# A change to a kernel

A Trainium2 kernel in raw Bass. Each change is traced through the code before it is run; then its result is given, and at the end why.

## The inputs

From the reference program:

~~~python
D_MODEL = 1024
BATCH = 1
SEQ = 256
DEPTH = 2
GRID_W = 64
CTX_LEN = 256
EPS = 1e-6
N_HEADS = 8
HEAD_DIM = 64
V_DIM = 2 * HEAD_DIM
QK_W = N_HEADS * 2 * HEAD_DIM
ATTN_W = N_HEADS * V_DIM
ROPE_HALF = HEAD_DIM // 2
ROPE_BASE = 10000.0
Q_BLOCK = 128
POOL_SIZES = (2, 4, 8, 16)
N_POOL_GROUPS = 4
POOL_W = D_MODEL
POOL_G = POOL_W // N_POOL_GROUPS
CONV_W = D_MODEL
CONV_K = 3
N_BRANCH = 3
N_MOD = 6
N_KEYS = 128
N_EXPERTS = N_KEYS * N_KEYS
PEER_HEADS = 8
PEER_TOPK = 16
PEER_QDIM = 256
PEER_HALF = PEER_QDIM // 2
PEER_CHUNK = 128
Q_OFF = 0
K_OFF = Q_OFF + QK_W
V_OFF = K_OFF + QK_W
POOL_OFF = V_OFF + ATTN_W
CIN_OFF = POOL_OFF + POOL_W
CB_OFF = CIN_OFF + CONV_W
CC_OFF = CB_OFF + CONV_W
GATE_OFF = CC_OFF + CONV_W
IN_W = GATE_OFF + N_BRANCH * D_MODEL
RET_HEADS = (3 * D_MODEL // 8) // HEAD_DIM
MOBA_HEADS = (3 * D_MODEL // 8) // HEAD_DIM
CONV_GROUPS = (D_MODEL // 4) // HEAD_DIM
RET_WIDTH = RET_HEADS * HEAD_DIM
MOBA_WIDTH = MOBA_HEADS * HEAD_DIM
def setup_inputs(seed=0):
    out = dict(first_inputs(seed))
    for name, value in second_inputs(seed + 1).items():
        if name != "x":
            out[name + "_2"] = value
    return out
def setup_inputs(seed=0):
    import zlib
    import numpy as np
    out = dict(_drawn_inputs(seed))
    spreads = {}
    factors = {'q_norm_g': 4.801,
     'k_norm_g': 4.751,
     'attn_norm_g': 3.327,
     'pool_scale': 2.853,
     'ffn1_norm_2': 4.408,
     'mix_norm_2': 2.769,
     'conv_b_2': 3.161,
     'conv_ln_g_2': 34.615,
     'conv_ln_b_2': 31.696,
     'ffn2_norm_2': 5.445,
     'final_norm_2': 7.434}
    for name, (base, spread) in spreads.items():
        noise = np.random.default_rng([zlib.crc32(name.encode()), seed]).standard_normal(out[name].shape)
        drawn = base * np.exp(spread * noise) if base else spread * noise
        out[name] = __import__('jax').numpy.asarray(drawn.astype(out[name].dtype))
    for name, factor in factors.items():
        out[name] = (out[name] * factor).astype(out[name].dtype)
    return out
~~~

## The kernel

This version passes the check below. Parts that the changes do not touch are left out, as marked.

~~~python
import math
from contextlib import ExitStack
import numpy as np
# ... lines 4 to 9 stand in the diff
ACT = mybir.ActivationFunctionType
X = mybir.AxisListType.X
D = 1024
TX = 256
KD = 8
NH = 8
EPS = 1e-6
POOL_OFF = 3072
CIN_OFF = 4096
CB_OFF = 5120
CC_OFF = 6144
GATE_OFF = 7168
DFF = 2816
FB = DFF // 128
# ... lines 24 to 30 left out
class Tok:
    def __init__(self, sem, need=False, count=0):
        self.sem, self.need, self.count = sem, need, count
class Engine:
    def __init__(self, sem):
        self.sem, self.ops, self.last = sem, [], None
# ... lines 37 to 39 left out
        self.last = tok
# ... lines 41 to 50 left out
        for _, _, _, _, tok, inc in self.ops:
# ... lines 52 to 56 left out
        for after, fn, args, kw, tok, inc in self.ops:
# ... lines 58 to 75 left out
class Slot:
    def __init__(self, ap, sem=None):
        self.ap, self.sem, self.count, self.free, self.held = ap, sem, 0, [], False
class Ring:
    def __init__(self, slots):
        self.slots, self.n = slots, 0
    def take(self):
        s = self.slots[self.n % len(self.slots)]
        self.n += 1
        return self.take() if s.held else s
def constants():
    t = np.arange(TX)
    ident = np.eye(128, dtype=np.float32)
    inv = (10000.0 ** (-np.arange(16, dtype=np.float64) / 16)).astype(np.float32)
    rows, cols = (t // 64).astype(np.float32), (t % 64).astype(np.float32)
    ang = np.concatenate([rows[:, None] * inv, cols[:, None] * inv], -1).astype(np.float64)
    rope = np.stack([np.cos(ang), np.sin(ang)], 1).astype(np.float32)
    pool = np.zeros((4, TX, TX), np.float32)
    for g, w in enumerate((2, 4, 8, 16)):
        lo, hi = w // 2, w - 1 - w // 2
# ... lines 96 to 102 left out
    mask = np.zeros((128, 256), np.float32)
# ... lines 104 to 106 left out
    misc = np.concatenate([ret, moba, np.arange(16)]).astype(np.float32)[None, :]
    return {
        "k_ident": ident,
        "k_rope": rope.reshape(TX, 64),
        "k_pool": pool.reshape(4 * TX, TX),
        "k_decay": decay.astype(np.float32).reshape(6 * TX, TX),
        "k_mask": mask,
        "k_misc": misc,
    }
def build(nc, I, out, taps=None):
    ctx = ExitStack()
    with ctx:
        def sb(name, shape, dt=F32):
            return ctx.enter_context(nc.sbuf_tensor(name, shape, dt))
        def sem(name):
            return ctx.enter_context(nc.semaphore(name))
        PE, AC, DV, SP, PO = (Engine(sem(f"s_{n}")) for n in ("pe", "act", "dve", "sp", "pool"))
        mm, tr = nc.tensor.matmul, nc.tensor.transpose
        act, copy = nc.scalar.activation, nc.scalar.copy
# ... lines 126 to 132 stand in the diff
            return BIG[:, at:at + b * D].rearrange("p (b n) -> p b n", b=b)
        class Place:
            pass
        first = Place()
        first.XT, first.QT, first.KT = by_col(0, 512), by_col(4096, 512), by_col(8192, 512)
        first.VV, first.MM, first.UU = by_tok(12288, 4), by_tok(16384, 4), by_tok(4096, 4)
        first.PL, first.CV, first.XC = first.KT, first.QT, first.XT
        second = Place()
        second.XT, second.QT, second.KT = by_col(0, 256), by_col(2048, 256), by_col(4096, 512)
        second.VV, second.MM, second.UU = by_tok(16384, 4), by_tok(12288, 2), by_tok(8192, 2)
        second.PL, second.CV, second.XC = by_col(10240, 256), by_col(8192, 256), by_col(10240, 256)
        second.AT, second.G0 = by_tok(8192, 2), by_tok(24576, 2)
# ... lines 145 to 167 stand in the diff
        gat = Ring([Slot(gbuf[:, i * 1024:(i + 1) * 1024], sem(f"s_g{i}")) for i in range(NG)])
        big = Ring([Slot(gbuf[:, i * 1024:(i + 1) * 1024]) for i in range(3)])
        tmp = Ring([Slot(gbuf[:, i * 512:(i + 1) * 512]) for i in range(6, 2 * NG)])
        wide = Ring([Slot(gbuf[:, i * 512:(i + 1) * 512]) for i in range(2 * NG)])
        side = Ring([Slot(sc[:, i * 512:(i + 1) * 512]) for i in range(4)] +
                    [Slot(BIG[:, 10240 + i * 512:10240 + (i + 1) * 512]) for i in range(4)])
        side4 = Ring(side.slots[0:4])
        sideb = Ring([Slot(BIG[:, 24576 + i * 1024:24576 + (i + 1) * 1024]) for i in range(2)])
        sts = Ring([Slot(st[:, i * 16:(i + 1) * 16]) for i in range(8)])
        small = [Slot(None, sem("s_small0"))]
        def new_small():
            small.append(Slot(None, sem(f"s_small{len(small)}")))
        def tap(name, ap, after):
            if taps is not None:
                s = Slot(None, sem("tap_" + name))
                d = nc.dram_tensor("tap_" + name, list(ap.shape), ap.dtype, kind="ExternalOutput").ap()
                taps.append(("tap_" + name, SP.dma(nc.sync.dma_start, s, d, ap, after=after)))
# ... lines 185 to 188 left out
        def fence():
            at = edge()
            for e in (PE, AC, DV):
                e.wait(at)
            return at
# ... lines 194 to 198 left out
        def load_small(dst, src, after=()):
            return SP.dma(nc.sync.dma_start, small[-1], dst, src, after=after)
        def load_w(src, rows, n):
            s = ring.take()
            dst = s.ap[:, 0:rows * n].rearrange("p (k n) -> p k n", k=rows)
            tok = SP.dma(nc.sync.dma_start, s, dst, src.rearrange("(k p) n -> p k n", p=128), after=s.free)
            return s, dst, tok
        def bc(ap, shape):
            return ap.to_broadcast(shape)
        t_id = load_small(ident[:, :], I["k_ident"])
        load_small(rope[:, :, :, :].rearrange("p b c f -> p b (c f)"),
                   I["k_rope"].rearrange("(b p) c -> p b c", p=128))
        load_small(mask[:, :], I["k_mask"])
        load_small(misc[:, :], I["k_misc"].to_broadcast([128, 56]))
        xr = I["x"].rearrange("a (b p) n -> p (a b) n", p=128)
        cr = I["ctx"].rearrange("a (b p) n -> p (a b) n", p=128)
        load_small(H[:, 0:2, :], xr)
        load_small(H[:, 2:4, :], cr)
        rows = sc[:, 0:1024]
        t_x = None
        for r0, n, src in ((0, 2, I["norm1_g"]), (2, 2, I["norm2_g"]), (4, 2, I["ffn1_norm_2"]), (6, 2, I["mix_norm_2"]),
                           (8, 2, I["ffn2_norm_2"]), (10, 1, I["c"]), (11, 1, I["c_ctx"].rearrange("(a n) -> a n", a=1)),
                           (12, 3, I["conv_w"][0]), (15, 3, I["conv_w"][1])):
            t_x = load_small(rows[r0:r0 + n, :], src)
# ... lines 223 to 229 stand in the diff
            t = PE(tr, b.ap[:, k * 18:(k + 1) * 18], rows[0:18, k * 128:(k + 1) * 128], ident[0:18, 0:18],
                   after=t_x)
        t_cols = AC(copy, cols[:, :, :], b.ap[:, 0:144].rearrange("p (k r) -> p k r", k=8), after=t)
        t1 = AC(act, cs[:, :, :], cols[:, :, CC:CC + 2], ACT.Sigmoid, after=t_cols)
        b.free = [t_cols]
        t_cs = DV(tt, cs[:, :, :], cs[:, :, :], cols[:, :, CC:CC + 2], ALU.mult, after=t1)
        t = DV(vcopy, posr, pos, after=t_x)
        b = ps.take()
        t = PE(tr, b.ap[:, 0:2], posr, ident[0:2, 0:2], after=t)
        t = DV(vcopy, posf[:, :], b.ap[:, 0:2], after=t)
        b.free = [t]
        for b2 in range(2):
            a0, a1 = ang[:, b2, 0, :], ang[:, b2, 1, :]
            t = DV(ts, a0, misc[:, 0:40], posf[:, b2:b2 + 1], None, ALU.mult, after=t)
            t = DV(ts, a1, a0, 1.0 / (2 * math.pi), MAGIC, ALU.mult, ALU.add, after=t)
            t = DV(ts, a1, a1, -MAGIC, None, ALU.add, after=t)
            for c in (TWO_PI_A, TWO_PI_B, TWO_PI_C):
                t = DV(stt, a0, a1, -c, a0, ALU.mult, ALU.add, after=t)
# ... lines 248 to 250 left out
            t = DV(ts, a1, a1, -1.0, HALF_PI, ALU.mult, ALU.add, after=t)
            t = AC(act, a0, a0, ACT.Sin, after=t)
            t = AC(act, a1, a1, ACT.Sin, after=t)
        t_ang = t
        def rstd(dst, ss, n, after):
            t = DV(ts, dst, ss, 1.0 / n, EPS, ALU.mult, ALU.add, after=after)
            t = AC(act, dst, dst, ACT.Sqrt, after=t)
            return DV(recip, dst, dst, after=t)
        def square_sum(tb, n, after):
            b = ps.take()
            t = AC(act, b.ap, H[:, tb, n * 512:(n + 1) * 512], ACT.Square, accum_out=ssq[:, tb, n:n + 1],
# ... lines 262 to 268 stand in the diff
            r = v.ap[:, 0:hi - lo]
            t = DV(tt, r, ssq[:, lo:hi, 0], ssq[:, lo:hi, 1], ALU.add, after=[sums, v.free, h_ready])
            for tb in tbs:
                t_ss[tb], t_rs[tb] = [], t
            t_r = rstd(r, r, D, t)
            for tb in tbs:
                s = (bufs or big).take()
                dg = s.ap[:, 0:128]
                t = DV(ts, dg, ident[:, :], v.ap[:, tb - lo:tb - lo + 1], None, ALU.mult, after=[t_r, s.free])
                v.free = [t]
                yield
                for half in range(2):
                    b = ps.take()
                    for j in range(4):
                        k = half * 4 + j
                        t2 = PE(mm, b.ap[:, j * 128:(j + 1) * 128], H[:, tb, k * 128:(k + 1) * 128], dg,
                                start=True, stop=True, after=[t, b.free, h_ready])
                    ev = []
                    yield
                    for j in range(4):
                        k = half * 4 + j
                        o, i = XT[:, k, (tb - t0) * 128:(tb - t0 + 1) * 128], b.ap[:, j * 128:(j + 1) * 128]
                        if half:
                            if shift is None:
                                ev.append(DV(ts, o, i, scale(k, tb), None, ALU.mult, after=t2))
                            else:
                                ev.append(DV(ts, o, i, scale(k, tb), shift(k, tb), ALU.mult, ALU.add, after=t2))
                        elif shift is None:
# ... lines 297 to 302 stand in the diff
        def gemm(bank, parts, after):
            n = len(parts)
            for i, (l, r) in enumerate(parts):
                t = PE(mm, bank, l, r, start=(i == 0), stop=(i == n - 1), after=after if i == 0 else ())
            return t
        def evac_copy(i, dst, src, after):
            if i % 2:
                return DV(vcopy, dst, src, after=after)
            return AC(copy, dst, src, after=after)
        def modulation(l, at, out):
            mrow = BIG[0:2, 4096:4096 + 6144]
            new_small()
            t_b = load_small(mrow, I["b_mod"][l:l + 1, :].to_broadcast([2, 6144]), after=at)
            for n in range(12):
                s, w, tw = load_w(I["w_mod"][l][:, n * 512:(n + 1) * 512], 8, 512)
                b = ps.take()
                t = gemm(b.ap[0:2, :], [(cs[:, k, :], w[:, k, :]) for k in range(8)], [tw, t_cs, b.free])
# ... lines 320 to 344 left out
        def head_norm(b, t_b, nh, w, gain, dst, after=(), bufs=None):
# ... lines 346 to 375 left out
        def qkv(l, L, XT, ns, tbs, t_xt, toks, bufs, t0=0):
            wl = I["w_in"][l]
# ... lines 378 to 388 left out
            for n in ns:
                s, w, tw = load_w(wl[:, n * 512:(n + 1) * 512], 8, 512)
                for tb in tbs:
# ... lines 392 to 408 left out
                    src = s1
                    yield
                    if tb < 2:
# ... lines 412 to 416 left out
                        src = s2
# ... lines 418 to 421 left out
        def attention(l, L, t_in):
            QT, KT, VV, MM = L.QT, L.KT, L.VV, L.AT
            hand_over(wide)
            def scores(u):
                u.v = sts.take()
                u.e, ts_ = [], []
                bs = []
# ... lines 429 to 441 left out
            def combine(u):
                v, (e0, e1), nk = u.v, u.e, u.nk
                t = DV(recip, v.ap[:, 2:4], v.ap[:, 2:4], after=u.t)
                t0 = DV(tt, v.ap[:, 3:4], v.ap[:, 3:4], lam[:, l:l + 1], ALU.mult, after=[t, t_lam])
# ... lines 446 to 469 left out
            def norm(qb, t):
# ... lines 471 to 479 left out
                t = DV(tt, m3, m3, bc(arow[:, :].unsqueeze(1), [128, 8, 128]), ALU.mult, after=[t, t_qkg])
            units = []
            for qb in (range(4) if l == 0 else range(2)):
                for h in range(NH):
                    u = Place()
                    u.qb, u.h, u.k0 = qb, h, 0 if qb < 2 else 256
                    u.nk = 512 - u.k0
                    units.append(u)
            arow8 = Slot(sc[:, 0:1024])
            arow8.free = edge()
            n = len(units)
            for i in range(n + 3):
                for lag, stage in ((0, scores), (2, turn), (3, values), (1, combine)):
# ... lines 493 to 499 stand in the diff
            NT = ntb * 128
            ns = ntb // 2
            wl = I["w_in"][l]
            ups = []
            for n in range(2):
                s, w, tw = load_w(wl[:, POOL_OFF + n * 512:POOL_OFF + (n + 1) * 512], 8, 512)
                for tb in range(ntb):
                    b = ps.take()
                    t = gemm(b.ap, [(XT[:, k, tb * 128:(tb + 1) * 128], w[:, k, :]) for k in range(8)],
                             [tw, t_xt, b.free])
                    yield
                    t2 = evac_copy(0, UU[:, tb, n * 512:(n + 1) * 512], b.ap, [t, at])
                    b.free = [t2]
                    ups.append(t2)
                s.free = [t]
            s, w, tw = load_w(I["k_pool"], 8, 256)
# ... lines 516 to 531 left out
            for hh in range(2):
# ... lines 533 to 535 left out
                for j in range(4):
                    cb = hh * 4 + j
                    bs = []
# ... lines 539 to 566 left out
            for n in range(2):
                nn = slice(n * 512, (n + 1) * 512)
                for br in range(3):
                    s, w, tw = load_w(wl[:, GATE_OFF + br * 1024 + n * 512:GATE_OFF + br * 1024 + (n + 1) * 512], 8, 512)
                    if br == 1:
                        s2, w2, _ = load_w(I["pool_w"][l].rearrange("g c d -> (g c) d"), 8, 256)
                        scale = s2.ap[:, 2048:3072]
# ... lines 574 to 577 left out
                    for tb in range(ntb):
                        tk = slice(tb * 128, (tb + 1) * 128)
# ... lines 580 to 618 left out
        def mixer_end(l, L, t_gate):
            XT, MM = L.XT, L.MM
# ... lines 621 to 623 left out
            xts = []
# ... lines 625 to 643 left out
        def project(wt, XT, tbs, xts, l, t_gate):
            hts = []
            for n in range(2):
                nn = slice(n * 512, (n + 1) * 512)
                s, w, tw = load_w(wt[:, nn], 8, 512)
                g, tg = None, None
                for tb in tbs:
                    if tb % 2 == 0 and t_gate is not None:
                        g, tg = gate_to_sb(l, 2, n, tb // 2, t_gate)
                    b = ps.take()
                    t = gemm(b.ap, [(XT[:, k, tb * 128:(tb + 1) * 128], w[:, k, :]) for k in range(8)],
                             [tw, xts, b.free])
                    s.free = [t]
                    if t_gate is None:
                        t = DV(tt, H[:, tb, nn], b.ap, H[:, tb, nn], ALU.add, after=t)
                        b.free = [t]
                    else:
                        m = tmp.take()
                        t = DV(tt, m.ap, b.ap, g.ap, ALU.mult, after=[t, tg, m.free])
                        b.free = [t]
                        g.free = [t]
                        t = DV(tt, H[:, tb, nn], H[:, tb, nn], m.ap, ALU.add, after=t)
                        m.free = [t]
                    hts.append(t)
                    square_sum(tb, n, t)
            return hts
        XN = by_tok(12288, 4)
        KY = BIG[:, 16384:18432].rearrange("p (c k) -> p c k", c=16)
        SS = BIG[:, 18432:20480].rearrange("p (c k) -> p c k", c=16)
        ACCB = BIG[:, 20480:21504]
        o = [21504]
        def small_f(n, dt=F32):
            a = BIG[:, o[0]:o[0] + n]
            o[0] += n
            assert o[0] <= 24576
            return a.bitcast(dt) if dt != F32 else a
        v16, i16, i16f = small_f(256), small_f(256, U32), small_f(256)
        tsc, posu, au, bu = small_f(128), small_f(128, U32), small_f(128, U32), small_f(128, U32)
# ... lines 682 to 688 stand in the diff
            fence()
            ntb = 4 if l == 0 else 2
            NT = ntb * 128
            PQ = BIG[:, 4096:4096 + 16 * NT].rearrange("p (c t) -> p c t", c=16)
            for tb in range(ntb):
                for half in range(2):
                    b = ps.take()
                    for j in range(4):
                        k = half * 4 + j
                        t = PE(tr, b.ap[:, j * 128:(j + 1) * 128], XT[:, k, tb * 128:(tb + 1) * 128], ident[:, :],
                               after=[b.free, t_xt])
                    t = evac_copy(half, XN[:, tb, half * 512:(half + 1) * 512], b.ap, t)
                    b.free = [t]
            s, w, tw = load_w(I["peer_keys"][l].rearrange("h i k d -> (h i k) d"), 16, 128)
            for c4 in range(4):
                b = ps.take()
# ... lines 705 to 709 left out
            for n in range(4):
                s, w, tw = load_w(I["peer_wq"][l][:, n * 512:(n + 1) * 512], 8, 512)
# ... lines 712 to 722 left out
        def route(l, PQ, tb):
# ... lines 724 to 781 left out
            g3 = gw.rearrange("p (h k) -> p h k", h=8)
# ... lines 783 to 792 left out
        def experts(l, tb, t_gate, out):
# ... lines 794 to 821 left out
            for n in range(2):
                nn = slice(n * 512, (n + 1) * 512)
                b, tg = gate_rows(l, 5, n, tb // 2, t_gate)
                t2 = DV(tt, ACCB[:, nn], ACCB[:, nn], b.ap, ALU.mult, after=[t, tg])
                b.free = [t2]
                t = DV(tt, H[:, tb, nn], H[:, tb, nn], ACCB[:, nn], ALU.add, after=t2)
                square_sum(tb, n, t)
            out.append(t)
        def run(gen):
            for _ in gen:
                pass
        def weave(main, other, every):
            n = 0.0
            for _ in main:
                n += 1
                while n >= every:
                    n -= every
                    next(other, None)
            run(other)
# ... lines 841 to 897 stand in the diff
            t_c = load_small(sc[0:31, 0:256], I["conv_w_2"][l], after=at)
            t_c = load_small(sc[31:32, 0:256], I["conv_b_2"][l:l + 1, :], after=at)
            load_small(sc[:, 256:512], I["conv_ln_g_2"][l:l + 1, :].to_broadcast([128, 256]), after=at)
            t_ln = load_small(sc[:, 512:768], I["conv_ln_b_2"][l:l + 1, :].to_broadcast([128, 256]), after=at)
            b = ps.take()
            for cb in range(2):
                t = PE(tr, b.ap[:, cb * 32:(cb + 1) * 32], sc[0:32, cb * 128:(cb + 1) * 128], ident[0:32, 0:32],
                       after=[b.free, t_ln])
# ... lines 906 to 914 stand in the diff
                    for j in range(3):
                        t = PE(tr, b.ap[:, j * 128:(j + 1) * 128], Z[:, tb, z0 + j * 128:z0 + (j + 1) * 128],
                               ident[:, :], after=[b.free, t4])
                    t = evac_copy(0, RT[:, q, :, tb * 128:(tb + 1) * 128],
                                  b.ap[:, 0:384].rearrange("p (j t) -> p j t", j=3), [t, at])
                    b.free = [t]
                    t_rt.append(t)
            def rotated(tb):
                cosr, sinr = ang[:, tb, 1, 0:32], ang[:, tb, 0, 0:32]
                cosm, sinm = ang[:, tb, 1, 32:40], ang[:, tb, 0, 32:40]
                out = []
                for (z0, w, cosx, sinx) in ((0, 32, cosr, sinr), (1536, 8, cosm, sinm)):
                    a, c = big.take(), big.take()
                    zz = Z[:, tb, z0:z0 + 768].rearrange("p (h w) -> p h w", h=12)[:, :, 0:2 * w]
# ... lines 929 to 933 left out
                    cb_ = bc(cosx.unsqueeze(1).unsqueeze(1), sh)
                    sb_ = bc(sinx.unsqueeze(1).unsqueeze(1), sh)
                    t1 = DV(tt, m1, z4, cb_, ALU.mult, after=[tz_[tb], a.free, t_ang])
                    t2 = DV(tt, m2, z4, sb_, ALU.mult, after=[c.free])
                    t3 = DV(tt, z4[:, :, 0, :], m1[:, :, 0, :], m2[:, :, 1, :], ALU.subtract, after=[t1, t2])
                    t4 = DV(tt, z4[:, :, 1, :], m1[:, :, 1, :], m2[:, :, 0, :], ALU.add, after=[t1, t2])
                    a.free = c.free = [t3, t4]
                    out += [t3, t4]
# ... lines 942 to 971 stand in the diff
            pad = pd.ap[:, 0:572].rearrange("p (c t) -> p c t", c=2)
            tz = DV(nc.vector.memset, pd.ap[:, 0:572], 0.0, after=pd.free)
            t = DV(tt, pad[:, :, 30:286], bs[0][0].ap.rearrange("p (c t) -> p c t", c=2),
                   sg.ap[:, 0:512].rearrange("p (c t) -> p c t", c=2), ALU.mult, after=[t, tz, bs[0][1]])
            bs[0][0].free = [t]
            tcv = []
            def taps31(t):
                for k in range(31):
                    for cb in range(2):
                        y = cv.ap[:, cb * 256:(cb + 1) * 256]
                        src = pad[:, cb, k:k + 256]
                        if k == 0:
                            tcv.append(DV(ts, y, src, CB31[:, cb, 0:1], CB31[:, cb, 31:32], ALU.mult, ALU.add,
                                          after=[t, cv.free, t_cw]))
                        else:
                            tcv[cb] = DV(stt, y, src, CB31[:, cb, k:k + 1], y, ALU.mult, ALU.add, after=tcv[cb])
# ... lines 988 to 1100 left out
            t = DV(tt, y2, y2, bc(sc[:, 256:512].unsqueeze(1), [128, 2, 256]), ALU.mult, after=[t, t_ln])
            t = DV(tt, y2, y2, bc(sc[:, 512:768].unsqueeze(1), [128, 2, 256]), ALU.add, after=t)
            s2.free = [t]
            t = AC(act, YM[:, 0:2, 768:1024], y2, ACT.Silu, after=[t, at])
            s1.free = [t]
            at = fence()
            if l == 0:
                tap("ym", YM[:, 0:2, :], edge())
            xts = []
            for tb in range(2):
                for half in range(2):
                    b = ps.take()
                    for j in range(4):
# ... lines 1114 to 1124 stand in the diff
            lam_init = 0.8 - 0.6 * math.exp(-0.3 * l)
            new_small()
            load_small(lv, I["lam_vecs"][l:l + 1].rearrange("a b c -> a (b c)").to_broadcast([128, 256]), after=at)
            load_small(qkg[:, 0, :], I["q_norm_g"][l:l + 1, :].to_broadcast([128, 64]), after=at)
            load_small(qkg[:, 1, :], I["k_norm_g"][l:l + 1, :].to_broadcast([128, 64]), after=at)
            t = load_small(arow[:, :], I["attn_norm_g"][l:l + 1, :].to_broadcast([128, 128]), after=at)
            t_g = DV(ts, arow[:, :], arow[:, :], 1.0 - lam_init, None, ALU.mult, after=t)
            l3 = lv.rearrange("p (a b c) -> p a b c", a=2, b=2)
            t = DV(tt, l3[:, :, 0, :], l3[:, :, 0, :], l3[:, :, 1, :], ALU.mult, after=t)
            t = DV(red, lam[:, 2:4], l3[:, :, 0, :], X, ALU.add, after=t)
            t = AC(act, lam[:, 2:4], lam[:, 2:4], ACT.Exp, after=t)
            t = DV(tt, lam[:, 3:4], lam[:, 3:4], lam[:, 2:3], ALU.subtract, after=t)
            return t_g, DV(ts, lam[:, l:l + 1], lam[:, 3:4], -lam_init, None, ALU.add, after=t)
        def colA(l, j):
            return lambda k, tb: modA[:, l, j, k, tb // 2:tb // 2 + 1]
        def colB(l, j):
            return lambda k, tb: modd[:, l, 3 * j, k, tb // 2:tb // 2 + 1]
        L = first
        t_mod, xts, t_qkv, last, hts = [], [], [], [], []
        for tb in range(4):
            for n in range(2):
                square_sum(tb, n, t_x)
        at = fence()
        run(modulation(0, at, t_mod))
        at = fence()
# ... lines 1150 to 1156 left out
        at = fence()
        run(mixer(0, L, xts, at, big, tmp, last))
        hts = mixer_end(0, L, t_mod)
        tap("h1", H[:, :, :], edge())
        fence()
        xts = []
# ... lines 1163 to 1168 left out
        L = second
        at = fence()
        t_mod1, xts, t_qkv, last = [], [], [], []
        def ahead():
# ... lines 1173 to 1178 left out
            for e in (PE, AC, DV):
                e.wait(xts)
# ... lines 1181 to 1186 left out
        run(norm_T(L.XC, range(2, 4), colA(1, 0), colB(1, 0), hc, xtc, t0=2))
        for q in wide.slots:
            q.free = xtc
        run(qkv(1, L, L.XC, range(2, 6), range(2, 4), xtc, t_qkv, wide, t0=2))
        attention(1, L, t_qkv)
        t = None
        for tb in range(2):
            t = DV(tt, L.AT[:, tb, :], L.AT[:, tb, :], L.G0[:, tb, :], ALU.mult, after=last)
            t = DV(tt, L.MM[:, tb, :], L.MM[:, tb, :], L.AT[:, tb, :], ALU.add, after=[t])
        hts = mixer_end(1, L, t_mod1)
        fence()
        xts = []
        run(norm_T(L.XT, range(2), colA(1, 1), colB(1, 1), hts, xts))
        PQ = peer_prep(1, L.XT, xts)
        h_ready = []
        run(route(1, PQ, 0))
        weave(experts(1, 0, t_mod1, h_ready), route(1, PQ, 1), 1.5)
# ... lines 1204 to 1217 stand in the diff
                         after=at)
        s_out = Slot(None, sem("s_out"))
        t_out = None
        for tb in range(2):
            s, v = big.take(), sts.take()
            t = DV(tt, v.ap[:, 1:2], ssq[:, tb, 0:1], ssq[:, tb, 1:2], ALU.add, after=[t_ss[tb], v.free])
            t = rstd(v.ap[:, 1:2], v.ap[:, 1:2], D, t)
            t = DV(stt, s.ap, H[:, tb, :], v.ap[:, 1:2], sc[:, 0:1024], ALU.mult, ALU.mult, after=[t, t_f])
            t_out = SP.dma(nc.sync.dma_start, s_out, out[0, tb * 128:(tb + 1) * 128, :], s.ap, after=t)
        SP.wait([t_out] + [t for _, t in taps or []])
        engines = (PE, AC, DV, SP, PO)
        for e in engines:
            e.number()
        block = ctx.enter_context(nc.Block())
        @block.tensor
        def _(eng):
            PE.emit(eng)
        @block.scalar
        def _(eng):
            AC.emit(eng)
        @block.vector
        def _(eng):
            DV.emit(eng)
        @block.gpsimd
        def _(eng):
            PO.emit(eng)
        @block.sync
        def _(eng):
# ... lines 1246 to 1269 left out
~~~

## The check

Each version is built for the chip and then run in the instruction-level simulator with its race detector on. The run must end, and the outputs must be finite and agree with the reference within bounds. A version can fail by a data race, a semaphore race, a deadlock, NaN or inf, wrong values, a read of memory that it has not written, or a refusal by the build. The simulator fills memory that was never written with NaN and refuses most reads of bytes that still belong to an earlier tile.

## Change 1, to the kernel above

~~~diff
--- before.py
+++ after.py
@@ -4,6 +4,7 @@
 import concourse.bass as bass
 from concourse import mybir
 F32 = mybir.dt.float32
+R32 = mybir.dt.float32r
 U32 = mybir.dt.uint32
 I32 = mybir.dt.int32
 ALU = mybir.AluOpType
@@ -126,7 +127,29 @@
         tt, ts, stt = nc.vector.tensor_tensor, nc.vector.tensor_scalar, nc.vector.scalar_tensor_tensor
         red, recip, vcopy = nc.vector.tensor_reduce, nc.vector.reciprocal, nc.vector.tensor_copy
         H = sb("H", [128, 4, D])
-        BIG = sb("BIG", [128, 26624])
+        wbuf = sb("wbuf", [128, 3 * 4096])
+        gbuf = sb("gbuf", [128, 6 * 1024])
+        sc = sb("sc", [128, 2048])
+        ident = sb("ident", [128, 128])
+        rope = sb("rope", [128, 2, 2, 32])
+        mask = sb("mask", [128, 256])
+        misc = sb("misc", [128, 56])
+        cols = sb("cols", [128, 8, 18])
+        modd = sb("modd", [128, 2, 6, 8, 2])
+        modA = sb("modA", [128, 2, 2, 8, 2])
+        cs = sb("cs", [128, 8, 2])
+        qkg = sb("qkg", [128, 2, 64])
+        lam = sb("lam", [128, 4])
+        ssq = sb("ssq", [128, 4, 2])
+        t_ss, t_rs = [[] for _ in range(4)], [None] * 4
+        ang = sb("ang", [128, 2, 2, 40])
+        st = sb("st", [128, 128])
+        posf = sb("posf", [128, 2])
+        arow = sb("arow", [128, 128])
+        idx = sb("idx", [128, 3, 128], U32)
+        CB31 = sb("CB31", [128, 2, 32])
+        scope = ExitStack()
+        BIG = scope.enter_context(nc.sbuf_tensor("BIG", [128, 26624], F32))
         def by_col(at, t):
             return BIG[:, at:at + 8 * t].rearrange("p (k t) -> p k t", k=8)
         def by_tok(at, b):
@@ -145,23 +168,6 @@
         first.AT = first.MM
         XT2 = second.XT
         NW, NG = 3, 6
-        wbuf = sb("wbuf", [128, NW * 4096])
-        gbuf = sb("gbuf", [128, NG * 1024])
-        sc = sb("sc", [128, 2048])
-        ident = sb("ident", [128, 128])
-        rope = sb("rope", [128, 2, 2, 32])
-        mask = sb("mask", [128, 256])
-        misc = sb("misc", [128, 56])
-        cols = sb("cols", [128, 8, 18])
-        modd = sb("modd", [128, 2, 6, 8, 2])
-        modA = sb("modA", [128, 2, 2, 8, 2])
-        cs = sb("cs", [128, 8, 2])
-        qkg = sb("qkg", [128, 2, 64])
-        lam = sb("lam", [128, 4])
-        ssq = sb("ssq", [128, 4, 2])
-        t_ss, t_rs = [[] for _ in range(4)], [None] * 4
-        ang = sb("ang", [128, 2, 2, 40])
-        st = sb("st", [128, 128])
         banks = [ctx.enter_context(nc.psum_tensor(f"ps{i}", [128, 512], F32)) for i in range(8)]
         ps = Ring([Slot(b[:, :]) for b in banks])
         ring = Ring([Slot(wbuf[:, i * 4096:(i + 1) * 4096], sem(f"s_w{i}")) for i in range(NW)])
@@ -223,7 +229,6 @@
         N1, N2, F1, MX, F2, CC, CW = 0, 2, 4, 6, 8, 10, 12
         pos = sc[0:2, 1024:1152].bitcast(I32)
         posr = sc[0:2, 1152:1280]
-        posf = sb("posf", [128, 2])
         t_x = load_small(pos, I["positions_2"].rearrange("a (b p) -> (a b) p", p=128))
         b = ps.take()
         for k in range(8):
@@ -262,7 +267,7 @@
                    after=[after, b.free, t_rs[tb]])
             b.free = [t]
             t_ss[tb].append(t)
-        def norm_T(XT, tbs, scale, shift, h_ready, toks, bufs=None, t0=0):
+        def norm_T(XT, tbs, scale, shift, h_ready, toks, bufs=None, t0=0, XL=None):
             lo, hi = tbs[0], tbs[-1] + 1
             sums = [t_ss[tb] for tb in tbs]
             v = sts.take()
@@ -297,6 +302,12 @@
                             ev.append(AC(act, o, i, ACT.Copy, scale=scale(k, tb), after=t2))
                         else:
                             ev.append(AC(act, o, i, ACT.Identity, bias=shift(k, tb), scale=scale(k, tb), after=t2))
+                    if XL is not None:
+                        for j in range(4):
+                            k = half * 4 + j
+                            tk = slice((tb - t0) * 128, (tb - t0 + 1) * 128)
+                            ev.append(DV(stt, XL[:, k, tk], b.ap[:, j * 128:(j + 1) * 128], scale(k, tb),
+                                         XT[:, k, tk].bitcast(F32), ALU.mult, ALU.subtract, after=ev[j]))
                     b.free = ev
                     toks += ev
                 s.free = [t2]
@@ -493,7 +504,6 @@
                     if 0 <= i - lag < n:
                         stage(units[i - lag])
             hand_over(big, tmp)
-        arow = sb("arow", [128, 128])
         def mixer(l, L, t_xt, at, bufs2, bufs1, last):
             XT, UU, PL, CV, MM = L.XT, L.UU, L.PL, L.CV, L.MM
             ntb = 4 if l == 0 else 2
@@ -682,7 +692,6 @@
         af, bf, mx8 = small_f(128), small_f(128), small_f(16)
         e1v, e2v = af, bf
         gates, hid, x2, wv = small_f(512), small_f(128), small_f(128), small_f(128)
-        idx = sb("idx", [128, 3, 128], U32)
         vmax, vidx, vrep = nc.vector.max, nc.vector.max_index, nc.vector.match_replace
         t_idx, t_gates = [None] * 4, [None] * 4
         def peer_prep(l, XT, t_xt):
@@ -841,57 +850,105 @@
         def both(*gens):
             for g in gens:
                 yield from g
-        GU = BIG[:, 4096:4096 + FB * 256].rearrange("p (f t) -> p f t", f=FB)
-        def ffn(gain, wg, wu, wd, h_ready):
-            at = fence()
-            XT, xts = XT2, []
-            run(norm_T(XT, range(2), lambda k, tb: cols[:, k, gain:gain + 1], None, h_ready, xts))
-            gts = []
+        class Pieces:
+            def __init__(self):
+                self.todo, self.ready, self.raw = [], [], {}
+            def add(self, key, src, rows, n, cut, last):
+                self.todo.append((key, src, rows, n, cut, last))
+            def fill(self):
+                key, src, rows, n, (k0, k1, c0, c1), last = self.todo.pop(0)
+                if key not in self.raw:
+                    self.raw[key] = load_w(src, rows, n)
+                s, w, tw = self.raw[key]
+                p = pairs.take()
+                m = (k1 - k0) * (c1 - c0)
+                hi = p.hi[:, 0:m].rearrange("p (k n) -> p k n", k=k1 - k0)
+                lo = p.lo[:, 0:m].rearrange("p (k n) -> p k n", k=k1 - k0)
+                t = AC(copy, hi, w[:, k0:k1, c0:c1], after=[tw, p.free])
+                t = DV(tt, lo, w[:, k0:k1, c0:c1], hi.bitcast(F32), ALU.subtract, after=t)
+                if last:
+                    s.free = [t]
+                    del self.raw[key]
+                self.ready.append((p, hi, lo, t))
+            def next(self):
+                if not self.ready:
+                    self.fill()
+                got = self.ready.pop(0)
+                while self.todo and len(self.ready) < len(pairs.slots) - 1:
+                    self.fill()
+                return got
+        pieces = Pieces()
+        def plan_ffn(wg, wu, wd, name):
             for n0 in range(0, DFF, 512):
                 m = min(512, DFF - n0)
-                a = load_w(wg[:, n0:n0 + m], 8, m)
-                c = load_w(wu[:, n0:n0 + m], 8, m)
                 for jp in range(0, m // 128, 2):
-                    bs = []
-                    for s, w, tw in (a, c):
-                        b = ps.take()
+                    for i, w in enumerate((wg, wu)):
                         for j in (jp, jp + 1):
-                            t = gemm(b.ap[:, (j - jp) * 256:(j - jp + 1) * 256],
-                                     [(w[:, k, j * 128:(j + 1) * 128], XT[:, k, 0:256]) for k in range(8)],
-                                     [tw, xts, b.free])
-                        s.free = [t]
-                        bs.append((b, t))
-                    g = tmp.take()
-                    t = AC(act, g.ap, bs[0][0].ap, ACT.Silu, after=[bs[0][1], g.free])
-                    bs[0][0].free = [t]
-                    f = n0 // 128 + jp
-                    t = DV(tt, GU[:, f:f + 2, :], bs[1][0].ap.rearrange("p (f t) -> p f t", f=2),
-                           g.ap.rearrange("p (f t) -> p f t", f=2), ALU.mult, after=[t, bs[1][1], at])
-                    bs[1][0].free = [t]
-                    g.free = [t]
-                    gts.append(t)
+                            pieces.add((name, i, n0), w[:, n0:n0 + m], 8, m, (0, 8, j * 128, (j + 1) * 128),
+                                       (j + 1) * 128 == m)
+            for n in range(2):
+                for k0, kn in ((0, 8), (8, 8), (16, 6)):
+                    for kk in range(0, kn, 2):
+                        pieces.add((name, n, k0, 0), wd[k0 * 128:(k0 + kn) * 128, n * 512:(n + 1) * 512], kn, 512,
+                                   (kk, kk + 2, 0, 512), kk + 2 == kn)
+        def plan_mix(wi, wo, name):
+            for n in (0, 1, 4, 5, 2, 3, 6):
+                for kk in range(0, 8, 2):
+                    pieces.add((name, n), wi[:, n * 384:(n + 1) * 384], 8, 384, (kk, kk + 2, 0, 384), kk == 6)
+            for j in range(4):
+                pieces.add((name, 7), wi[:, 2688:3200], 8, 512, (0, 8, j * 128, (j + 1) * 128), j == 3)
+            for n in range(2):
+                for kk in range(0, 8, 2):
+                    pieces.add((name, 8 + n), wo[:, n * 512:(n + 1) * 512], 8, 512, (kk, kk + 2, 0, 512), kk == 6)
+        def three(bank, parts, start, stop, after):
+            n = len(parts)
+            for i, ((lh, ll), (rh, rl)) in enumerate(parts):
+                PE(mm, bank, lh, rh, start=(start and i == 0), stop=False, after=after if i == 0 else ())
+                PE(mm, bank, lh, rl, start=False, stop=False)
+                t = PE(mm, bank, ll, rh, start=False, stop=(stop and i == n - 1))
+            return t
+        def ffn(gain, h_ready):
+            xts = []
+            run(norm_T(XH, range(2), lambda k, tb: cols[:, k, gain:gain + 1], None, h_ready, xts, XL=XL))
+            gts = []
+            for f in range(0, FB, 2):
+                bs = []
+                for _ in range(2):
+                    b = ps.take()
+                    for j in range(2):
+                        p, hi, lo, tw = pieces.next()
+                        t = three(b.ap[:, j * 256:(j + 1) * 256],
+                                  [((hi[:, k, :], lo[:, k, :]), (XH[:, k, :], XL[:, k, :])) for k in range(8)],
+                                  True, True, [tw, xts, b.free])
+                        p.free = [t]
+                    bs.append((b, t))
+                g = tmp.take()
+                t = AC(act, g.ap, bs[0][0].ap, ACT.Silu, after=[bs[0][1], g.free])
+                bs[0][0].free = [t]
+                t = DV(tt, g.ap, bs[1][0].ap, g.ap, ALU.mult, after=[t, bs[1][1]])
+                bs[1][0].free = [t]
+                g3 = g.ap.rearrange("p (f t) -> p f t", f=2)
+                t = AC(copy, GH[:, f:f + 2, :], g3, after=[t])
+                t = DV(tt, GL[:, f:f + 2, :], g3, GH[:, f:f + 2, :].bitcast(F32), ALU.subtract, after=[t])
+                g.free = [t]
+                gts.append(t)
             hts = []
             for n in range(2):
                 nn = slice(n * 512, (n + 1) * 512)
                 bb = [ps.take(), ps.take()]
-                for k0, kn in ((0, 8), (8, 8), (16, 6)):
-                    s, w, tw = load_w(wd[k0 * 128:(k0 + kn) * 128, nn], kn, 512)
+                for k in range(0, FB, 2):
+                    p, hi, lo, tw = pieces.next()
                     for tb in range(2):
-                        for k in range(kn):
-                            t = PE(mm, bb[tb].ap, GU[:, k0 + k, tb * 128:(tb + 1) * 128], w[:, k, :],
-                                   start=(k0 + k == 0), stop=(k0 + k == FB - 1), after=[tw, gts, bb[tb].free])
-                        if k0 == 16:
+                        tk = slice(tb * 128, (tb + 1) * 128)
+                        t = three(bb[tb].ap, [((GH[:, k + q, tk], GL[:, k + q, tk]), (hi[:, q, :], lo[:, q, :]))
+                                              for q in range(2)], k == 0, k + 2 == FB, [tw, gts, bb[tb].free])
+                        if k + 2 == FB:
                             t2 = DV(stt, H[:, tb, nn], bb[tb].ap, 0.5, H[:, tb, nn], ALU.mult, ALU.add, after=t)
                             hts.append(t2)
                             bb[tb].free = [t2]
                             square_sum(tb, n, t2)
-                    s.free = [t]
+                    p.free = [t]
             return hts
-        Z = BIG[:, 4096:4096 + 2 * 2688].rearrange("p (b n) -> p b n", b=2)
-        RT = BIG[:, 16384:16384 + 3072].rearrange("p (q j t) -> p q j t", q=4, j=3)
-        YM = by_tok(12288, 2)
-        CB31 = sb("CB31", [128, 2, 32])
-        DEC = None
         def mix2(l, h_ready):
             at = fence()
             new_small()
@@ -906,9 +963,8 @@
             t_cw = AC(copy, CB31[:, :, :], b.ap[:, 0:64].rearrange("p (c k) -> p c k", c=2), after=t)
             b.free = [t_cw]
             gain = MX + l
-            XT, xts = XT2, []
-            run(norm_T(XT, range(2), lambda k, tb: cols[:, k, gain:gain + 1], None, h_ready, xts))
-            wl = I["w_in_2"][l]
+            xts = []
+            run(norm_T(XH, range(2), lambda k, tb: cols[:, k, gain:gain + 1], None, h_ready, xts, XL=XL))
             def turned(tb, t4):
                 for q, z0 in enumerate((0, 384, 1536, 1920)):
                     b = ps.take()
@@ -942,30 +998,34 @@
                 return out
             tz_, t_rt, t_rot = [[], []], [], []
             for n in (0, 1, 4, 5, 2, 3, 6):
-                s, w, tw = load_w(wl[:, n * 384:(n + 1) * 384], 8, 384)
                 if n == 2:
                     t_rot = [rotated(0), rotated(1)]
                 if n == 6:
                     turned(0, t_rot[0])
                     turned(1, t_rot[1])
-                for tb in range(2):
-                    b = ps.take()
-                    t = gemm(b.ap[:, 0:384], [(XT[:, k, tb * 128:(tb + 1) * 128], w[:, k, :]) for k in range(8)],
-                             [tw, xts, b.free])
+                bb = [ps.take(), ps.take()]
+                for kk in range(0, 8, 2):
+                    p, hi, lo, tw = pieces.next()
+                    for tb in range(2):
+                        tk = slice(tb * 128, (tb + 1) * 128)
+                        t = three(bb[tb].ap[:, 0:384],
+                                  [((XH[:, kk + q, tk], XL[:, kk + q, tk]), (hi[:, q, :], lo[:, q, :]))
+                                   for q in range(2)], kk == 0, kk == 6, [tw, xts, bb[tb].free])
+                    p.free = [t]
+                for tb, b in enumerate(bb):
                     t2 = evac_copy(0, Z[:, tb, n * 384:(n + 1) * 384], b.ap[:, 0:384], [t, at])
                     b.free = [t2]
                     tz_[tb].append(t2)
-                s.free = [t]
-            s, w, tw = load_w(wl[:, 2688:3200], 8, 512)
             bs = []
             for pair in range(2):
                 b = ps.take()
                 for j in range(2):
-                    jj = pair * 2 + j
-                    t = gemm(b.ap[:, j * 256:(j + 1) * 256],
-                             [(w[:, k, jj * 128:(jj + 1) * 128], XT[:, k, 0:256]) for k in range(8)], [tw, b.free])
+                    p, hi, lo, tw = pieces.next()
+                    t = three(b.ap[:, j * 256:(j + 1) * 256],
+                              [((hi[:, k, :], lo[:, k, :]), (XH[:, k, :], XL[:, k, :])) for k in range(8)],
+                              True, True, [tw, b.free])
+                    p.free = [t]
                 bs.append((b, t))
-            s.free = [t]
             sg, pd, cv = big.take(), big.take(), big.take()
             t = AC(act, sg.ap[:, 0:512], bs[1][0].ap, ACT.Sigmoid, after=[bs[1][1], sg.free])
             bs[1][0].free = [t]
@@ -1114,11 +1174,29 @@
                         k = half * 4 + j
                         t = PE(tr, b.ap[:, j * 128:(j + 1) * 128], YM[:, tb, k * 128:(k + 1) * 128], ident[:, :],
                                after=[b.free])
-                    t = evac_copy(half, XT[:, half * 4:half * 4 + 4, tb * 128:(tb + 1) * 128],
-                                  b.ap.rearrange("p (j t) -> p j t", j=4), t)
+                    o = (slice(None), slice(half * 4, half * 4 + 4), slice(tb * 128, (tb + 1) * 128))
+                    b3 = b.ap.rearrange("p (j t) -> p j t", j=4)
+                    t = AC(copy, XH[o], b3, after=t)
+                    t = DV(tt, XL[o], b3, XH[o].bitcast(F32), ALU.subtract, after=t)
                     b.free = [t]
                     xts.append(t)
-            return project(I["w_out_2"][l], XT2, range(2), xts, l, None)
+            hts = []
+            for n in range(2):
+                nn = slice(n * 512, (n + 1) * 512)
+                bb = [ps.take(), ps.take()]
+                for kk in range(0, 8, 2):
+                    p, hi, lo, tw = pieces.next()
+                    for tb in range(2):
+                        tk = slice(tb * 128, (tb + 1) * 128)
+                        t = three(bb[tb].ap, [((XH[:, kk + q, tk], XL[:, kk + q, tk]), (hi[:, q, :], lo[:, q, :]))
+                                              for q in range(2)], kk == 0, kk == 6, [tw, xts, bb[tb].free])
+                        if kk == 6:
+                            t2 = DV(tt, H[:, tb, nn], bb[tb].ap, H[:, tb, nn], ALU.add, after=t)
+                            hts.append(t2)
+                            bb[tb].free = [t2]
+                            square_sum(tb, n, t2)
+                    p.free = [t]
+            return hts
         for e in (PE, AC, DV):
             e.wait([t_x, t_id])
         def layer_rows(l, lv, at):
@@ -1204,14 +1282,32 @@
         run(experts(1, 1, t_mod1, h_ready))
         tap("h3", H[:, :, :], edge())
         hand_over(gat, big, tmp)
+        scope.close()
+        XH, XL = sb("XH", [128, 8, 256], R32), sb("XL", [128, 8, 256], R32)
+        phi, plo = sb("phi", [128, 4, 1024], R32), sb("plo", [128, 4, 1024], R32)
+        pairs = Ring([Slot(None) for _ in range(4)])
+        for i, p in enumerate(pairs.slots):
+            p.hi, p.lo = phi[:, i, :], plo[:, i, :]
+        with ExitStack() as gated:
+            GH = gated.enter_context(nc.sbuf_tensor("GH", [128, FB, 256], R32))
+            GL = gated.enter_context(nc.sbuf_tensor("GL", [128, FB, 256], R32))
+        Z = sb("Z", [128, 2, 2688])
+        RT = sb("RT", [128, 4, 3, 256])
+        YM = sb("YM", [128, 2, 1024])
         for l in range(2):
-            h_ready = ffn(F1 + l, I["ffn1_wg_2"][l], I["ffn1_wu_2"][l], I["ffn1_wd_2"][l], h_ready)
+            plan_ffn(I["ffn1_wg_2"][l], I["ffn1_wu_2"][l], I["ffn1_wd_2"][l], (l, 0))
+            plan_mix(I["w_in_2"][l], I["w_out_2"][l], (l, 1))
+            plan_ffn(I["ffn2_wg_2"][l], I["ffn2_wu_2"][l], I["ffn2_wd_2"][l], (l, 2))
+        for l in range(2):
+            fence()
+            h_ready = ffn(F1 + l, h_ready)
             if l == 0:
                 tap("g1", H[:, 0:2, :], edge())
             h_ready = mix2(l, h_ready)
             if l == 0:
                 tap("g2", H[:, 0:2, :], edge())
-            h_ready = ffn(F2 + l, I["ffn2_wg_2"][l], I["ffn2_wu_2"][l], I["ffn2_wd_2"][l], h_ready)
+            fence()
+            h_ready = ffn(F2 + l, h_ready)
         at = fence()
         new_small()
         t_f = load_small(sc[:, 0:1024], I["final_norm_2"].rearrange("(a n) -> a n", a=1).to_broadcast([128, 1024]),
~~~

### Trace

1. The hunks, in order.
- `R32 = mybir.dt.float32r` is added.
- The small SBUF tensors are allocated before `BIG`; `BIG` moves to its own `scope`. `posf`, `arow`, `idx` and `CB31` move up; their old lines go.
- `norm_T` gains `XL`: four VectorE `stt` per half, reading PSUM slot `b` and `XT.bitcast(F32)`.
- `Pieces`, `plan_ffn`, `plan_mix`, `three`: weights are split into `hi` (ScalarE) and `lo` (VectorE), and three matmuls are issued per product. `ffn` is rewritten and loses its own `fence()`. `GU`, `Z`, `RT` and `YM` leave `BIG`.
- `mix2` uses `XH`, `XL` and `pieces`; `evac_copy` into `Z` moves after the k loop; the output projection is inlined.
- Tail: `scope.close()`, new tensors `XH`, `XL`, `phi`, `plo` (float32r), `GH` and `GL` in a closed scope, then `Z`, `RT`, `YM`; a `fence()` before each `ffn`.

2. Space per partition. The persistent set is `H` 16384 + `wbuf` 49152 + `gbuf` 24576 + `sc` 8192 = 98304 B. The small tensors add 512+512+1024+224+576+768+256+64+512+16+32+640+512+8+512+1536+256 = 7960 B, giving 106264 B. With `BIG` (106496 B) the total is 212760 B, the same set as before, under about 208 KiB. After `scope.close()`: `XH`+`XL` 16384, `phi`+`plo` 32768, `GH`+`GL` 2×22528 = 45056, total 94208 B. `Z` 21504 + `RT` 12288 + `YM` 8192 = 41984 B, which is below 45056. Even with no reuse of the `gated` bytes... that case would be 49152+45056+41984 = 136192 B, above 106496, so the fit depends on the exit of `gated` freeing its bytes, which is what leaving the context does. With reuse the peak is 94208 B, and it fits.

3. Aliasing from that reuse: `Z`, `RT`, `YM` can overlay `GH`/`GL`. Can `mix2` write `Z` while the down projection reads `GH`? `mix2` opens with `at = fence()`, and the `Z` and `RT` copies carry `[t, at]`. The reverse direction, `GH`/`GL` written over `Z`, `RT` and `YM`, follows the `fence()` before the second `ffn`. The first use of `XH`/`phi` over old `BIG` bytes follows the `fence()` at the loop head. The body of `edge` is left out. Weight DMAs land only in `wbuf`, which `BIG` never held. Each phase writes the columns that it reads before reading them: `GH[:, f:f+2]` for f = 0..20 covers all 22 blocks, and `Z` gets n = 0..6, 7×384 = 2688 columns.

4. Counts of pieces. `plan_ffn`: n0 = 0, 512, …, 2560, with m = 256 last, gives 22 column blocks × 2 weights = 44. `ffn` consumes 11 × 2 × 2 = 44, in the order wg j, wg j+1, wu j, wu j+1, so `bs[0]` is the gate. Down: 2 × (4+4+3) = 22 against 2 × 11. `plan_mix`: 28 + 4 + 8 = 40 against 28 + 4 + 8. The keys `(name, i, n0)`, `(name, n, k0, 0)` and `(name, n)` do not collide. Sizes m are 1024 or 768, within the 1024 of a pair. The streams agree.

5. The pair ring. First `next()`: fills piece 0, pops it, fills 1, 2, 3 (`len(ready) < 3`). Second `next()`: pops 1, fills piece 4 into pair 0, whose `p.free = [t]` was set after the matmuls on piece 0. In general, piece k+3 reuses the pair of piece k−1, already released, and `AC(copy, hi, …, after=[tw, p.free])` holds; `lo` follows through `after=t`. Matmuls complete in program order, so the last token of `three` covers the earlier ones.

6. The weight ring, 3 slots. Loads go wg0→slot 2, wu0→0, wg512→1, wu512→2. wg0's `last` piece is number 5 and wu512 is first asked for at piece 10, so `s.free` is set by then. `s.free` is the VectorE subtract, which follows the ScalarE copy; earlier cuts are covered by the in-order queues. One question is open: prefetch across phases keeps a raw slot (`wo`, n = 8) held while the middle of `mix2` runs. If that middle takes from `ring`, as a `k_decay` load might, it could wrap onto that slot with a stale `free`. Those lines (988 to 1100) are left out.

7. Deadlock from prefetch? Fill of piece k+3 on ScalarE waits for the matmuls of piece k−1, which were traced earlier. Every `after` names a token traced before it, so no cycle forms.

8. PSUM flags. In the gate loop, two groups share one bank in columns 0:256 and 256:512. The second `start=True` clears the bits after the first group has finished, and the Trainium skill, "PSUM — Partial Sum Buffer", states that only bits are cleared, not data. In the down loops `bb[0]` and `bb[1]` are different banks, with `start` at k == 0 and `stop` at the last. `turned` takes its banks before `bb` is taken. The `Z` copies wait on the last matmul of tb = 1, which covers tb = 0. No group is broken.

9. `norm_T` with `XL`. For half = 0, four ScalarE activations read slots j = 0..3 of bank `b`, each `after=t2` only. The new `DV(stt, XL[:, k, tk], b.ap[:, j*128:(j+1)*128], …, after=ev[j])` for j = 0 waits on `ev[0]` alone. It can read columns 0:128 of `b` while ScalarE is still reading columns 128:256, 256:384 and 384:512 for `ev[1..3]`. Both cover 128 partitions of one bank. Is a read beside a read harmless? The same page says no: ScalarE-read with VectorE-read on one bank × quadrant raises `PSUM_COLLISION`, at disjoint columns too. Before the change, each bank had one reading engine per half. No line orders VectorE's j = 0 read after `ev[3]`. This first occurs in the first `ffn`, tb = 0, half = 0. For half = 1 all readers are VectorE, and `after=ev[j]` orders the read of `XT`.

10. Other two-engine readers. In the `YM` transposes, `AC(copy, XH[o], b3)` is followed by `DV(tt, XL[o], b3, …, after=t)` over the whole bank, so they are serial, with one PSUM input. `stt` also has a single PSUM input. In `ffn`, `Silu` and the multiply use different banks.

11. float32r operands. ScalarE and VectorE write R32 outputs; both matmul operands are R32; no DMA writes them, so the cast rule for DMA does not arise. Whether the build accepts these engine writes, the Trainium skill does not say. The product drops only lo×lo, a small term; `shift` is None wherever `XL` is passed, so `XL = b·scale − XH` is the right remainder.

12. Weighing. A build refusal over float32r would come first but no printed rule supports it. The ring question of step 6 rests on unprinted lines. The unordered ScalarE and VectorE reads of one PSUM bank in step 9 are present in the instruction streams on every build and are met at the first `ffn`. The forecast is a data race by PSUM bank conflict; a pass remains possible if read beside read on a bank is not flagged.

Verdict before the run: it fails with a data race (chance of passing: 30 in 100).

### Result

The version failed with a data race.

~~~text
PsumBankConflict: PSUM bank conflict (core 0): DVE READ(ps6) and the earlier Activation READ(ps6) both use PSUM bank 6, partitions 0-31, and nothing orders them: the earlier instruction is Activation instruction #566 and engine DVE is only synchronized with Activation instructions through #563.
Prior Instruction I-12006 : ACT Activation out=[dt.float32r@XH_set+768:[[2048, 128], [1, 128]]] in=[dt.float32@ps6_set+384:[[512, 128], [1, 128]], 0, dt.float32@cols_set+58:[[144, 128], [1, 1]], 0] func=ActivationFunctionType.Copy  update:S[s_act]++1
Current Instruction I-20663 : DVE TensorScalarPtr wait:S[s_act]>=563 out=[dt.float32r@XL_set:[[2048, 128], [1, 128]]] in=[dt.float32@ps6_set:[[512, 128], [1, 128]], dt.float32@cols_set+4:[[144, 128], [1, 1]], dt.float32@XH_set:[[2048, 128], [1, 128]]] op0=AluOpType.mult reverse0=False op1=AluOpType.subtract reverse1=False apply_transpose=False is_tensor_scalar_addr=False is_scalar_tensor_tensor=True is_tensor_tensor_scan=False negate_second_output=False  update:S[s_dve]++1
~~~

## Trying a fix

Step 9 found this. Activation #566, reading `ps6_set+384`, is the j = 3 evacuation; the DVE instruction writing `XL_set` is j = 0, and its wait of 563 is `ev[0]`. The repair tried here places every `XL` read after `ev[3]`, for half = 0 the last ScalarE read of the bank.

~~~diff
--- before.py
+++ after.py
@@ -308,5 +308,5 @@
                             tk = slice((tb - t0) * 128, (tb - t0 + 1) * 128)
                             ev.append(DV(stt, XL[:, k, tk], b.ap[:, j * 128:(j + 1) * 128], scale(k, tb),
-                                         XT[:, k, tk].bitcast(F32), ALU.mult, ALU.subtract, after=ev[j]))
+                                         XT[:, k, tk].bitcast(F32), ALU.mult, ALU.subtract, after=ev[3]))
                     b.free = ev
                     toks += ev
~~~

With half = 0, `ev[3]` has count 566 and covers `ev[0]` to `ev[2]`, so no VectorE read meets a ScalarE read of bank 6. With half = 1 it is an earlier VectorE token and still orders each `XT` read. No cycle, space or piece count changes. The first fault may have hidden another: the held `wo` slot of step 6, or the precision of float32r. These keep the chance below certainty. Chance of passing: 71 in 100.

The patched version passed the check.

The run confirms that the race is gone and that it hid no second failure in this check; the patched version was not run on a chip. The patch cures the fault. It gives up the overlap of the VectorE remainders with the ScalarE evacuations of the same bank. For `half` = 1 `ev[j]` was already enough, so j = 0 to 2 wait there for slightly more than needed. No other printed place needs mending.

## Why change 1 failed

The rule comes from the Trainium skill, "PSUM — Partial Sum Buffer": two engines that access one bank and quadrant at the same time collide, read against read and at disjoint columns included. Before the change, `if half:` gave each bank one reading engine. A chip would be harmed wherever the two reads overlap in time (not run): the page reports `PSUM_COLLISION`, status 1004, and mostly wrong data for colliding readers.

The trace in hindsight. Step 9 decided it, and it holds. The build accepted the space of step 2 and the float32r writes of step 11. Steps 3 and 6 rested on left-out lines (`edge`, the middle of `mix2`). The patched version keeps those lines and the simulator raised nothing there, which settles nothing about the chip. The doubt of step 12 is closed: read beside read is flagged.

To carry over. When a change adds a reader of a PSUM bank on a second engine, list every access to that bank and quadrant by the first engine, and check that each of them is ordered before or after each new read, not only the one on the same columns. Where they all come first, as here, a wait that covers the last of them is enough.
